# A change to a kernel

A Trainium2 kernel in Tile. Each change is traced through the code before it is run; then its result is given, and at the end why.

## The inputs

From the reference program:

~~~python
D_MODEL = 1024
BATCH = 1
SEQ = 512
DEPTH = 1
CHUNK = 128
SGU_WIDTH = D_MODEL
SGU_GROUPS = 4
SGU_GROUP_DIM = SGU_WIDTH // SGU_GROUPS
RET_HEADS = 4
RET_QK_DIM = 256
RET_V_DIM = 256
RET_WIDTH = RET_HEADS * RET_V_DIM
D_FF = 2816
ROPE_BASE = 10000.0
NORM_EPS = 1e-6
IN_WIDTHS = (SGU_WIDTH, SGU_WIDTH, RET_HEADS * RET_QK_DIM, RET_HEADS * RET_QK_DIM,
             RET_WIDTH, RET_WIDTH, D_MODEL, D_MODEL)
IN_WIDTH = sum(IN_WIDTHS)
kernel_name = "hybrid_sgu_retention_macaron_block"
_drawn_inputs = setup_inputs
def setup_inputs(seed: int = 0) -> dict:
    key = jax.random.key(seed)
    ks = jax.random.split(key, 24)
    L, D = DEPTH, D_MODEL
    def nrm(k, shape, scale):
        return jax.random.normal(k, shape, jnp.float32) * scale
    base_logit = jnp.log(2.0 ** (5.0 + jnp.arange(RET_HEADS, dtype=jnp.float32)) - 1.0)
    return {
        "x": nrm(ks[0], (BATCH, SEQ, D), 1.0),
        "ffn1_norm": 1.0 + nrm(ks[1], (L, D), 0.02),
        "ffn1_w_gate": nrm(ks[2], (L, D, D_FF), D ** -0.5),
        "ffn1_w_up": nrm(ks[3], (L, D, D_FF), D ** -0.5),
        "ffn1_w_down": nrm(ks[4], (L, D_FF, D), D_FF ** -0.5),
        "mix_norm": 1.0 + nrm(ks[5], (L, D), 0.02),
        "w_in": nrm(ks[6], (L, D, IN_WIDTH), D ** -0.5),
        "b_in": nrm(ks[7], (L, IN_WIDTH), 0.02),
        "sgu_norm_g": 1.0 + nrm(ks[8], (L, SGU_WIDTH), 0.02),
        "sgu_norm_b": nrm(ks[9], (L, SGU_WIDTH), 0.02),
        "sgu_w_s": nrm(ks[10], (L, SGU_GROUPS, CHUNK, CHUNK), CHUNK ** -0.5),
        "sgu_b_s": 1.0 + nrm(ks[11], (L, SGU_GROUPS, CHUNK), 0.1),
        "ret_decay_logit": jnp.broadcast_to(base_logit, (L, 2, RET_HEADS)) + nrm(ks[12], (L, 2, RET_HEADS), 0.05),
        "w_branch_a": nrm(ks[13], (L, SGU_WIDTH, D), SGU_WIDTH ** -0.5),
        "w_branch_b": nrm(ks[14], (L, RET_WIDTH, D), RET_WIDTH ** -0.5),
        "w_out": nrm(ks[15], (L, D, D), D ** -0.5),
        "ffn2_norm": 1.0 + nrm(ks[16], (L, D), 0.02),
        "ffn2_w_gate": nrm(ks[17], (L, D, D_FF), D ** -0.5),
        "ffn2_w_up": nrm(ks[18], (L, D, D_FF), D ** -0.5),
        "ffn2_w_down": nrm(ks[19], (L, D_FF, D), D_FF ** -0.5),
        "final_norm": 1.0 + nrm(ks[20], (D,), 0.02),
    }
def setup_inputs(seed=0):
    import zlib
    import numpy as np
    out = dict(_drawn_inputs(seed))
    spreads = {}
    factors = {'ffn1_norm': 5.317,
     'mix_norm': 3.243,
     'b_in': 3.532,
     'sgu_norm_g': 71.14,
     'sgu_norm_b': 65.517,
     'ffn2_norm': 31.209,
     'final_norm': 25.865,
     'sgu_b_s': 12.9,
     'ret_decay_logit': 4.048}
    for name, (base, spread) in spreads.items():
        noise = np.random.default_rng([zlib.crc32(name.encode()), seed]).standard_normal(out[name].shape)
        drawn = base * np.exp(spread * noise) if base else spread * noise
        out[name] = __import__('jax').numpy.asarray(drawn.astype(out[name].dtype))
    for name, factor in factors.items():
        out[name] = (out[name] * factor).astype(out[name].dtype)
    return out
~~~

## The kernel

This version passes the check below.

~~~python
from contextlib import ExitStack
import numpy as np
import concourse.bass as bass
import concourse.tile as tile
from concourse import mybir
from concourse._compat import with_exitstack
F32 = mybir.dt.float32
F32R = mybir.dt.float32r
BF16 = mybir.dt.bfloat16
AF = mybir.ActivationFunctionType
ALU = mybir.AluOpType
P = 128
WARM = 9
S = 512
D = 1024
KT = D // P
DFF = 2816
NF = DFF // P
HEADS = 4
NT = S // P
CHUNK = 128
GROUPS = 4
EPS = 1e-6
ENGINES = {mybir.EngineType.PE, mybir.EngineType.SP, mybir.EngineType.Activation, mybir.EngineType.DVE, mybir.EngineType.Pool}
EW = S + 3 * P
OFF_U, OFF_V, OFF_Q, OFF_K, OFF_VR, OFF_G, OFF_GA, OFF_GB = (i * 1024 for i in range(8))
C_G1, C_GM, C_G2, C_GF, C_B = 0, 8, 16, 24, 32
C_N = 96
R_BV, R_BVR, R_SG, R_SB, R_BS, R_DEC = 0, 1024, 2048, 3072, 4096, 4608
R_N = 4616
@with_exitstack
def block_kernel(ctx, tc, xT, wg1, wu1, wd1, w_in, wa, wb, wo, wg2, wu2, wd2, cols_d, rows_d, ws_d, cos_d, sin_d, out):
    nc = tc.nc
    act = ctx.enter_context(tc.tile_pool(name="act", bufs=60))
    wp = ctx.enter_context(tc.tile_pool(name="wp", bufs=2))
    sc = ctx.enter_context(tc.tile_pool(name="sc", bufs=6))
    sm = ctx.enter_context(tc.tile_pool(name="sm", bufs=2))
    const = ctx.enter_context(tc.tile_pool(name="const", bufs=1))
    ps = ctx.enter_context(tc.tile_pool(name="ps", bufs=8, space=bass.MemoryType.PSUM))
    dram = ctx.enter_context(tc.tile_pool(name="dram", bufs=1, space=bass.MemoryType.DRAM))
    def A(name, dt=F32R):
        return act.tile([P, S], dt, tag="act", name=name)
    def T(name):
        return sc.tile([P, S], F32, tag="t", name=name)
    def PS(name):
        return ps.tile([P, S], F32, tag="ps", name=name)
    cols = const.tile([P, C_N], F32, name="cols")
    ones = const.tile([P, P], F32, name="ones")
    nc.vector.memset(ones, 1.0)
    ones_r = const.tile([P, P], F32R, name="ones_r")
    nc.vector.tensor_copy(ones_r, ones)
    ident = const.tile([P, P], F32, name="ident")
    nc.gpsimd.memset(ident, 0.0)
    nc.gpsimd.affine_select(out=ident, in_=ident, compare_op=ALU.not_equal, fill=1.0, base=0,
                            pattern=[[-1, P]], channel_multiplier=1)
    neghalf = const.tile([P, NT], F32, name="neghalf")
    nc.vector.memset(neghalf, -0.5)
    def split(src, name, lo_pool=None):
        hi = A(name + "_hi")
        nc.scalar.copy(hi, src)
        lo = A(name + "_lo") if lo_pool is None else lo_pool.tile([P, S], F32R, tag="lo", name=name + "_lo")
        nc.vector.tensor_tensor(out=lo, in0=src, in1=hi.bitcast(F32), op=ALU.subtract)
        return hi, lo
    def load_w(w, k0, nk, c0, nc_, name):
        raw = wp.tile([P, nk, nc_], F32, tag="raw", name=name + "_raw")
        nc.sync.dma_start(
            out=raw, in_=w[k0 * P:(k0 + nk) * P, c0:c0 + nc_].rearrange("(k p) c -> p k c", p=P))
        hi = wp.tile([P, nk, nc_], F32R, tag="whi", name=name + "_whi")
        nc.scalar.copy(hi, raw)
        lo = wp.tile([P, nk, nc_], F32R, tag="wlo", name=name + "_wlo")
        nc.vector.tensor_tensor(out=lo, in0=raw, in1=hi.bitcast(F32), op=ALU.subtract)
        return hi, lo
    def mm3(o, lhi, llo, rhi, rlo, first, last):
        nc.tensor.matmul(o, lhi, rhi, start=first, stop=False)
        nc.tensor.matmul(o, lhi, rlo, start=False, stop=False)
        nc.tensor.matmul(o, llo, rhi, start=False, stop=last)
    def proj(o, wt, j, acts, first=True, last=True):
        whi, wlo = wt
        n = len(acts)
        for k, (hi, lo) in enumerate(acts):
            mm3(o, whi[:, k, j * P:(j + 1) * P], wlo[:, k, j * P:(j + 1) * P], hi, lo,
                first and k == 0, last and k == n - 1)
    class Norm:
        def __init__(self, name):
            self.name, self.acc = name, None
        def add(self, src):
            sq = T(self.name + "_sq")
            self.ins = [nc.scalar.activation(sq, src, AF.Square).ins]
            if self.acc is not None:
                self.ins.append(nc.vector.tensor_tensor(out=sq, in0=sq, in1=self.acc, op=ALU.add).ins)
            self.acc = sq
        def behind(self):
            stack = ExitStack()
            for ins in self.ins:
                stack.enter_context(tc.issue_after(ins))
            return stack
        def stats(self, n):
            pt = PS(self.name + "_pss")
            pv = pt[:, 0:2 * NT].rearrange("p (j two) -> p j two", two=2)
            for j in range(NT):
                nc.tensor.matmul(pv[:, j, :], self.acc[:, j * P:(j + 1) * P], ones[:, 0:2], start=True, stop=True)
            var = sm.tile([P, NT], F32, tag="var", name=self.name + "_var")
            nc.vector.tensor_scalar(out=var, in0=pv[:, :, 0], scalar1=1.0 / n, scalar2=EPS, op0=ALU.mult, op1=ALU.add)
            tok = sm.tile([P, NT], F32, tag="tok", name=self.name + "_tok")
            nc.gpsimd.tensor_tensor(out=tok, in0=var, in1=neghalf, op=ALU.pow)
            tok_hi = sm.tile([P, NT], F32R, tag="tok_hi", name=self.name + "_tok_hi")
            nc.vector.tensor_copy(tok_hi, tok)
            tok_lo = sm.tile([P, NT], F32, tag="tok_lo", name=self.name + "_tok_lo")
            nc.vector.tensor_tensor(out=tok_lo, in0=tok, in1=tok_hi.bitcast(F32), op=ALU.subtract)
            self.diag = []
            for part, t in (("hi", tok_hi.bitcast(F32)), ("lo", tok_lo)):
                dg = A(self.name + "_diag_" + part)
                nc.vector.tensor_tensor(
                    out=dg.rearrange("p (j i) -> p j i", i=P),
                    in0=ident.unsqueeze(1).broadcast_to([P, NT, P]),
                    in1=t.unsqueeze(2).broadcast_to([P, NT, P]), op=ALU.mult)
                self.diag.append(dg)
            return tok
        def spread(self):
            pb = PS(self.name + "_pbc")
            nc.tensor.matmul(pb, ones_r, self.diag[0], start=True, stop=False)
            nc.tensor.matmul(pb, ones_r, self.diag[1], start=False, stop=True)
            return pb
        def spread_sb(self):
            bc = A(self.name + "_bc", F32)
            nc.scalar.copy(bc, self.spread())
            return bc
    def scaled_split(x, col, name):
        g = cols[:, col:col + 1]
        hi = A(name + "_hi")
        nc.scalar.activation(hi, x, AF.Copy, scale=g)
        lo = A(name + "_lo")
        nc.vector.scalar_tensor_tensor(out=lo, in0=x, scalar=g, in1=hi.bitcast(F32), op0=ALU.mult, op1=ALU.subtract)
        return hi, lo
    started = []
    def ffn(tag, x, h, norm, wg, wu, wd, on_x, first=None, last=None, last_weights=None, aside=None):
        bc = None
        hidden = {}
        chunks = [(0, 8), (8, 8), (16, 6)]
        def weights(p):
            wgt = load_w(wg, 0, KT, p * 256, 256, f"{tag}g{p}")
            with norm.behind() if p == 0 else ExitStack():
                return wgt, load_w(wu, 0, KT, p * 256, 256, f"{tag}u{p}")
        def gate_up(p, wt):
            nonlocal bc
            pss = []
            for j in range(2):
                pg = PS(f"{tag}pg")
                proj(pg, wt[0], j, h)
                if bc is None and j == 0:
                    norm.stats(D)
                pu = PS(f"{tag}pu")
                proj(pu, wt[1], j, h)
                pss.append((pg, pu))
                if bc is None:
                    bc = norm.spread_sb()
            return pss
        def evacuate(p, pss):
            for j, (pg, pu) in enumerate(pss):
                tgt = T(f"{tag}tg")
                nc.vector.tensor_tensor(out=tgt, in0=pg, in1=bc, op=ALU.mult)
                nc.scalar.activation(tgt, tgt, AF.Silu)
                tut = T(f"{tag}tu")
                nc.vector.tensor_tensor(out=tut, in0=pu, in1=bc, op=ALU.mult)
                nc.vector.tensor_tensor(out=tut, in0=tut, in1=tgt, op=ALU.mult)
                hidden[2 * p + j] = split(tut, f"{tag}hid")
        def down(c):
            f0, nf = chunks[c]
            acts = [hidden.pop(f0 + i) for i in range(nf)]
            for mp in range(4):
                wt = load_w(wd, f0, nf, mp * 256, 256, f"{tag}d{c}_{mp}")
                pd = [PS(f"{tag}pd") for _ in range(2)]
                for j in range(2):
                    proj(pd[j], wt, j, acts[:-2], last=False)
                for j in range(2):
                    whi, wlo = wt
                    for i, (hi, lo) in enumerate(acts[-2:]):
                        k = nf - 2 + i
                        mm3(pd[j], whi[:, k, j * P:(j + 1) * P], wlo[:, k, j * P:(j + 1) * P], hi, lo, False, i == 1)
                for j in range(2):
                    m = 2 * mp + j
                    nc.vector.scalar_tensor_tensor(out=x[m], in0=pd[j], scalar=0.5, in1=x[m], op0=ALU.mult, op1=ALU.add)
                    if c == len(chunks) - 1:
                        on_x(m)
        p0 = 0
        if first is not None:
            with tc.manual_schedule(engines=ENGINES):
                pss0 = first([(PS(f"{tag}pg"), PS(f"{tag}pu")) for _ in range(2)])
                wt = weights(1)
                for k in range(KT):
                    norm.add(x[k])
                pss = gate_up(1, wt)
                for eng in (mybir.EngineType.SP, mybir.EngineType.Activation, mybir.EngineType.DVE):
                    started.append([i for i in nc.cur_bb.bb.instructions if i.engine == eng][-1])
            evacuate(0, pss0)
            evacuate(1, pss)
            p0 = 2
        for p in range(p0, NF // 2):
            wt = weights(p)
            if last is not None and p == NF // 2 - 1:
                last_w = last_weights(wd, *chunks[2])
            evacuate(p, gate_up(p, wt))
            if p == 4:
                down(0)
            if p == 6 and aside is not None:
                aside()
            if p == 8:
                down(1)
        if last is None:
            down(2)
        else:
            f0, nf = chunks[2]
            last(last_w, [hidden.pop(f0 + i) for i in range(nf)])
    x = [A(f"x{k}", F32) for k in range(KT)]
    h = []
    norm = Norm("n1")
    def first(pss):
        warm = T("warm")
        nc.vector.memset(warm[:, 0:S // 2], 0.0)
        nc.scalar.activation(neghalf, neghalf, AF.Silu)
        nc.vector.memset(neghalf, -0.5)
        pw = PS("warm")
        for _ in range(WARM):
            nc.tensor.matmul(pw, warm[:, 0:P // 2].bitcast(BF16), warm[:, 0:S // 2].bitcast(BF16), start=True, stop=True)
        for k in range(KT):
            nc.sync.dma_start(out=x[k], in_=xT[k * P:(k + 1) * P, :])
            if k == 0:
                nc.sync.dma_start(out=cols, in_=cols_d)
            raw = A("first_raw", F32)
            for i, w in enumerate((wg1, wu1)):
                nc.sync.dma_start(out=raw[:, 256 * i:256 * (i + 1)], in_=w[k * P:(k + 1) * P, 0:256])
            h.append(scaled_split(x[k], C_G1 + k, "h1"))
            whi, wlo = split(raw, "first")
            for j in range(2):
                for i in range(2):
                    js = slice(256 * i + j * P, 256 * i + (j + 1) * P)
                    mm3(pss[j][i], whi[:, js], wlo[:, js], *h[k], k == 0, k == KT - 1)
        return pss
    h2, norm2 = [], Norm("n2")
    x_dram = dram.tile([D, S], F32, name="x_dram")
    def on_x1(m):
        h2.append(scaled_split(x[m], C_GM + m, "h2"))
        norm2.add(x[m])
        nc.sync.dma_start(out=x_dram[m * P:(m + 1) * P, :], in_=x[m])
    hctx = ExitStack()
    hp = hctx.enter_context(tc.tile_pool(name="hp", bufs=1))
    cos = hp.tile([P, S], F32, name="cos")
    sin = hp.tile([P, S], F32, name="sin")
    bvr = hp.tile([P, D], F32, name="bvr")
    E = [hp.tile([P, EW], F32, name=f"E{hd}") for hd in range(HEADS)]
    def tables():
        with tc.issue_after(started[0]), tc.issue_after(started[1]), tc.issue_after(started[2]):
            nc.sync.dma_start(out=cos, in_=cos_d)
            nc.sync.dma_start(out=sin, in_=sin_d)
            nc.sync.dma_start(out=bvr, in_=rows_d[:, R_BVR:R_BVR + D].partition_broadcast(P))
            dec = hp.tile([P, 8], F32, name="dec")
            nc.sync.dma_start(out=dec, in_=rows_d[:, R_DEC:R_DEC + 8].partition_broadcast(P))
            lg = hp.tile([P, 8], F32, name="lg")
            e = hp.tile([P, 8], F32, name="lg_e")
            s1 = hp.tile([P, 8], F32, name="lg_s")
            s2 = hp.tile([P, 8], F32, name="lg_s2")
            pl = hp.tile([P, 8], F32, name="lg_p")
            nc.vector.scalar_tensor_tensor(out=e, in0=dec, scalar=-1.0, in1=dec, op0=ALU.mult, op1=ALU.min)
            nc.scalar.activation(e, e, AF.Exp)
            nc.vector.tensor_scalar(out=s1, in0=e, scalar1=2.0, scalar2=None, op0=ALU.add)
            nc.vector.reciprocal(out=s1, in_=s1)
            nc.vector.tensor_tensor(out=s1, in0=s1, in1=e, op=ALU.mult)
            nc.vector.tensor_tensor(out=s2, in0=s1, in1=s1, op=ALU.mult)
            nc.vector.memset(pl, 0.0)
            for n in range(17, 1, -2):
                nc.vector.scalar_tensor_tensor(out=pl, in0=pl, scalar=1.0 / n, in1=s2, op0=ALU.add, op1=ALU.mult)
            nc.vector.scalar_tensor_tensor(out=pl, in0=pl, scalar=1.0, in1=s1, op0=ALU.add, op1=ALU.mult)
            nc.vector.tensor_scalar(out=lg, in0=dec, scalar1=0.0, scalar2=None, op0=ALU.min)
            nc.vector.scalar_tensor_tensor(out=lg, in0=pl, scalar=-2.0, in1=lg, op0=ALU.mult, op1=ALU.add)
            dd = wp.tile([P, 2, EW], F32, tag="raw", name="dd")
            dlt, dneg = dd[:, 0, :], dd[:, 1, :]
            nc.gpsimd.iota(dlt, pattern=[[1, EW]], base=-3 * P, channel_multiplier=-1, allow_small_or_imprecise_dtypes=True)
            nc.vector.tensor_scalar(out=dneg, in0=dlt, scalar1=-1.0, scalar2=0.0, op0=ALU.mult, op1=ALU.max)
            nc.vector.tensor_scalar(out=dlt, in0=dlt, scalar1=0.0, scalar2=None, op0=ALU.max)
            for hd in range(HEADS):
                t = E[hd]
                nc.vector.tensor_scalar(out=t, in0=dlt, scalar1=lg[:, hd:hd + 1], scalar2=None, op0=ALU.mult)
                nc.vector.scalar_tensor_tensor(out=t, in0=dneg, scalar=lg[:, 4 + hd:5 + hd], in1=t, op0=ALU.mult, op1=ALU.add)
                nc.scalar.activation(t, t, AF.Exp)
    ffn("a", x, h, norm, wg1, wu1, wd1, on_x1, first, aside=tables)
    del h, x
    def bias(col):
        return cols[:, C_B + col // P:C_B + col // P + 1]
    def tok_proj(o, wt, j0, nk, j, k0, first, last):
        whi, wlo = wt
        for i in range(nk):
            k = k0 + i
            hi, lo = h2[k][0][:, j * P:(j + 1) * P], h2[k][1][:, j * P:(j + 1) * P]
            mm3(o, hi, lo, whi[:, i, :], wlo[:, i, :], first and i == 0, last and i == nk - 1)
    def tok_block(col, name, between=None):
        pv = [PS(name) for _ in range(NT)]
        for half in range(2):
            wt = load_w(w_in, 4 * half, 4, col, 512, f"{name}{half}")
            for j in range(NT):
                tok_proj(pv[j], wt, 0, 4, j, 4 * half, half == 0, half == 1)
            if half == 0 and between is not None:
                between()
        return pv
    a, r = [], []
    q0 = load_w(w_in, 0, KT, OFF_Q, 256, "q0")
    with hctx:
        bc = tok = None
        def v_pair(hp_):
            pv = tok_block(OFF_VR + 512 * hp_, "pv")
            out_ = []
            for j in range(NT):
                t = T("vt")
                nc.vector.scalar_tensor_tensor(out=t, in0=pv[j], scalar=tok[:, j:j + 1],
                                               in1=bvr[:, 512 * hp_:512 * hp_ + 512], op0=ALU.mult, op1=ALU.add)
                out_.append(split(t, "v"))
            return out_
        def rot(off, hd, name, between=None, wt=None):
            nonlocal bc
            col = off + 256 * hd
            if wt is None:
                wt = load_w(w_in, 0, KT, col, 256, f"{name}{hd}")
            tt = []
            for j in range(2):
                pq = PS(name)
                proj(pq, wt, j, h2)
                tt.append(pq)
                if j == 0 and between is not None:
                    between()
            if bc is None:
                bc = norm2.spread_sb()
            for j in range(2):
                t = T(name + "t")
                nc.vector.tensor_tensor(out=t, in0=tt[j], in1=bc, op=ALU.mult)
                tt[j] = t
            b1, b2 = bias(col), bias(col + P)
            res = []
            for j in range(2):
                c1, c2, op = (cos, sin, ALU.subtract) if j == 0 else (sin, cos, ALU.add)
                q1 = T(name + "c")
                nc.vector.scalar_tensor_tensor(out=q1, in0=tt[0], scalar=b1, in1=c1, op0=ALU.add, op1=ALU.mult)
                q2 = T(name + "s")
                nc.vector.scalar_tensor_tensor(out=q2, in0=tt[1], scalar=b2, in1=c2, op0=ALU.add, op1=ALU.mult)
                nc.vector.tensor_tensor(out=q1, in0=q1, in1=q2, op=op)
                res.append(split(q1, name))
            return res
        def scores(hd, q, k):
            pt = []
            for m in range(NT):
                po = PS("psc")
                ms = slice(m * P, (m + 1) * P)
                for d in range(2):
                    mm3(po, k[d][0][:, ms], k[d][1][:, ms], q[d][0], q[d][1], d == 0, d == 1)
                t = T("pt")
                o = 3 * P - P * m
                nc.vector.scalar_tensor_tensor(out=t, in0=po, scalar=1.0 / 16, in1=E[hd][:, o:o + S],
                                               op0=ALU.mult, op1=ALU.mult)
                pt.append(split(t, "pt"))
            return pt
        def gate_r(hd, st=None):
            col = OFF_G + 256 * hd
            wt = load_w(w_in, 0, KT, col, 256, f"g{hd}")
            res = []
            for j in range(2):
                pg = PS("pg")
                proj(pg, wt, j, h2)
                if j == 0 and st is not None:
                    r_out(st)
                t = A("g", F32)
                nc.vector.tensor_tensor(out=t, in0=pg, in1=bc, op=ALU.mult)
                nc.scalar.activation(t, t, AF.Silu, bias=bias(col + P * j))
                res.append(t)
            return res
        def pv_mm(hd, v, pt, g):
            hv = 256 * (hd % 2)
            nrm = Norm("nr")
            pr = []
            for d in range(2):
                po = PS("pr")
                vs = slice(hv + P * d, hv + P * d + P)
                for m in range(NT):
                    mm3(po, v[m][0][:, vs], v[m][1][:, vs], pt[m][0], pt[m][1], m == 0, m == NT - 1)
                nrm.add(po)
                pr.append(po)
            return nrm, pr, g
        def r_out(st):
            nrm, pr, g = st
            rbc = nrm.spread_sb()
            for d in range(2):
                t = T("rt")
                nc.vector.tensor_tensor(out=t, in0=pr[d], in1=rbc, op=ALU.mult)
                nc.vector.tensor_tensor(out=t, in0=t, in1=g[d], op=ALU.mult)
                r.append(split(t, "r"))
        def stats2():
            nonlocal tok
            tok = norm2.stats(D)
        st = v = None
        for hd in range(HEADS):
            if hd == 0:
                q = rot(OFF_Q, hd, "q", stats2, q0)
            else:
                q = rot(OFF_Q, hd, "q")
            if hd == 0:
                with norm2.behind():
                    k0 = load_w(w_in, 0, KT, OFF_K, 256, "k0")
                k = rot(OFF_K, hd, "k", wt=k0)
            else:
                k = rot(OFF_K, hd, "k")
            if hd > 0:
                st = pv_mm(hd - 1, v, pt, g)
            if hd % 2 == 0:
                v = v_pair(hd // 2)
            pt = scores(hd, q, k)
            if hd > 0:
                st[0].stats(256)
            g = gate_r(hd, st)
        del q, k
    with ExitStack() as sctx:
        gp = sctx.enter_context(tc.tile_pool(name="gp", bufs=1))
        ws = gp.tile([P, GROUPS, CHUNK], F32, name="ws")
        nc.sync.dma_start(out=ws, in_=ws_d)
        rows = {}
        for nm, off, n in (("bv", R_BV, D), ("bs", R_BS, 512)):
            t = gp.tile([P, n], F32, name=nm)
            nc.sync.dma_start(out=t, in_=rows_d[:, off:off + n].partition_broadcast(P))
            rows[nm] = t
        vv = [[None, None] for _ in range(NT)]
        stats = gp.tile([P, NT, 2, nc.vector.BN_STATS_DIM], F32, name="stats")
        for half in range(2):
            pv = tok_block(OFF_V + 512 * half, "pva", (lambda: last_st[0].stats(256)) if half == 1 else None)
            if half == 0:
                last_st = pv_mm(HEADS - 1, v, pt, g)
                del v, pt, g
            else:
                r_out(last_st)
            for j in range(NT):
                t = A("va", F32)
                nc.vector.scalar_tensor_tensor(out=t, in0=pv[j], scalar=tok[:, j:j + 1],
                                               in1=rows["bv"][:, 512 * half:512 * half + 512],
                                               op0=ALU.mult, op1=ALU.add)
                nc.scalar.activation(t, t, AF.Gelu)
                nc.vector.bn_stats(out=stats[:, j, half, :], in_=t)
                vv[j][half] = t
        sg = gp.tile([P, D], F32, name="sg")
        nc.sync.dma_start(out=sg, in_=rows_d[:, R_SG:R_SG + D].partition_broadcast(P))
        sb = gp.tile([P, D], F32, name="sb")
        nc.sync.dma_start(out=sb, in_=rows_d[:, R_SB:R_SB + D].partition_broadcast(P))
        mv = gp.tile([P, NT, 2], F32, name="mv")
        for j in range(NT):
            nc.vector.bn_aggr(out=mv[:, j, :], in_=stats[:, j])
        vr = gp.tile([P, NT], F32, name="vr")
        nc.vector.tensor_scalar(out=vr, in0=mv[:, :, 1], scalar1=EPS, scalar2=None, op0=ALU.add)
        nc.gpsimd.tensor_tensor(out=vr, in0=vr, in1=neghalf, op=ALU.pow)
        def v_norm(half):
            hs = slice(512 * half, 512 * half + 512)
            for j in range(NT):
                t = vv[j][half]
                nc.vector.tensor_scalar(out=t, in0=t, scalar1=mv[:, j, 0:1], scalar2=vr[:, j:j + 1],
                                        op0=ALU.subtract, op1=ALU.mult)
                nc.vector.tensor_tensor(out=t, in0=t, in1=sg[:, hs], op=ALU.mult)
                nc.vector.tensor_tensor(out=t, in0=t, in1=sb[:, hs], op=ALU.add)
        us = {}
        def u_pair(p):
            wt = load_w(w_in, 0, KT, OFF_U + 256 * p, 256, f"u{p}")
            for j in range(2):
                i = 2 * p + j
                pu = PS("pu")
                proj(pu, wt, j, h2)
                t = A("ut", F32)
                nc.vector.tensor_tensor(out=t, in0=pu, in1=bc, op=ALU.mult)
                nc.scalar.activation(t, t, AF.Gelu, bias=bias(OFF_U + P * i))
                us[i] = t
        def s_pair(p):
            for j in range(2):
                i = 2 * p + j
                g_ = i // 2
                po = PS("psg")
                for n in range(NT):
                    nc.tensor.matmul(po[:, n * CHUNK:(n + 1) * CHUNK],
                                     vv[n][i // 4][:, (i % 4) * P:(i % 4 + 1) * P], ws[:, g_, :],
                                     start=True, stop=True)
                t = T("st")
                nc.vector.tensor_tensor(
                    out=t.rearrange("p (n c) -> p n c", c=CHUNK),
                    in0=po.rearrange("p (n c) -> p n c", c=CHUNK),
                    in1=rows["bs"][:, g_ * CHUNK:(g_ + 1) * CHUNK].unsqueeze(1).broadcast_to([P, NT, CHUNK]),
                    op=ALU.add)
                nc.vector.tensor_tensor(out=t, in0=t, in1=us.pop(i), op=ALU.mult)
                a.append(split(t, "a"))
        u_pair(0)
        v_norm(0)
        u_pair(1)
        u_pair(2)
        s_pair(0)
        v_norm(1)
        s_pair(1)
        u_pair(3)
        s_pair(2)
        s_pair(3)
    mix = []
    for mp in range(4):
        tga = load_w(w_in, 0, KT, OFF_GA + 256 * mp, 256, f"ga{mp}")
        tgb = load_w(w_in, 0, KT, OFF_GB + 256 * mp, 256, f"gb{mp}")
        gates = []
        for off, wt in ((OFF_GA, tga), (OFF_GB, tgb)):
            for j in range(2):
                pg = PS("pgt")
                proj(pg, wt, j, h2)
                t = T("gt")
                nc.vector.tensor_tensor(out=t, in0=pg, in1=bc, op=ALU.mult)
                nc.scalar.activation(t, t, AF.Sigmoid, bias=bias(off + P * (2 * mp + j)))
                gates.append(t)
        ta = load_w(wa, 0, KT, 256 * mp, 256, f"wa{mp}")
        pas = []
        for j in range(2):
            pa = PS("pa")
            proj(pa, ta, j, a)
            nc.vector.tensor_tensor(out=gates[j], in0=pa, in1=gates[j], op=ALU.mult)
        tb = load_w(wb, 0, KT, 256 * mp, 256, f"wb{mp}")
        for j in range(2):
            pb = PS("pb")
            proj(pb, tb, j, r)
            nc.vector.tensor_tensor(out=gates[2 + j], in0=pb, in1=gates[2 + j], op=ALU.mult)
            nc.vector.tensor_tensor(out=gates[j], in0=gates[j], in1=gates[2 + j], op=ALU.add)
            mix.append(split(gates[j], "mix"))
    del a, r, h2
    x = []
    for k in range(KT):
        t = A(f"xb{k}", F32)
        nc.sync.dma_start(out=t, in_=x_dram[k * P:(k + 1) * P, :])
        x.append(t)
    h3, norm3 = [], Norm("n3")
    for mp in range(4):
        wt = load_w(wo, 0, KT, 256 * mp, 256, f"wo{mp}")
        for j in range(2):
            m = 2 * mp + j
            po = PS("po")
            proj(po, wt, j, mix)
            nc.vector.tensor_tensor(out=x[m], in0=po, in1=x[m], op=ALU.add)
            h3.append(scaled_split(x[m], C_G2 + m, "h3"))
            norm3.add(x[m])
    del mix
    lp = ctx.enter_context(tc.tile_pool(name="lp", bufs=6))
    def last_weights(wd, f0, nf):
        w = {}
        for cp in range(2):
            for k0 in range(0, nf, 3):
                raw = wp.tile([P, 3, 512], F32, tag="raw", name="last_raw")
                nc.sync.dma_start(out=raw, in_=wd[(f0 + k0) * P:(f0 + k0 + 3) * P, 512 * cp:512 * cp + 512].rearrange(
                    "(k p) c -> p k c", p=P))
                for i in range(3):
                    w[cp, k0 + i] = split(raw[:, i, :], "last", lp if cp else None)
        return w
    def last(w, acts):
        nf = len(acts)
        HS = S // 2
        nt = NT // 2
        class Half:
            def __init__(self, half):
                self.hs = slice(half * HS, (half + 1) * HS)
                self.acc = T("n4_acc")[:, 0:HS]
                self.sqs = [self.acc]
                self.xg = wp.tile([P, KT, HS], F32, tag="raw", name="n4_xg")
            def down(self, ms, split_k=True):
                pd = {m: PS("bpd")[:, 0:HS] for m in ms}
                for ks in (range(nf - 2), range(nf - 2, nf)) if split_k else (range(nf),):
                    for m in ms:
                        cs = slice((m % 4) * P, (m % 4 + 1) * P)
                        for k in ks:
                            whi, wlo = w[m // 4, k]
                            mm3(pd[m], whi[:, cs], wlo[:, cs], acts[k][0][:, self.hs], acts[k][1][:, self.hs],
                                k == 0, k == nf - 1)
                for m in ms:
                    xm = x[m][:, self.hs]
                    nc.vector.scalar_tensor_tensor(out=xm, in0=pd[m], scalar=0.5, in1=xm, op0=ALU.mult, op1=ALU.add)
                    if m == 0:
                        nc.scalar.activation(self.acc, xm, AF.Square)
                    else:
                        sq = T("n4_sq")[:, 0:HS]
                        nc.scalar.activation(sq, xm, AF.Square)
                        if m < KT - 2:
                            nc.vector.tensor_tensor(out=self.acc, in0=self.acc, in1=sq, op=ALU.add)
                        else:
                            self.sqs.append(sq)
                    nc.scalar.activation(self.xg[:, m, :], xm, AF.Copy, scale=cols[:, C_GF + m:C_GF + m + 1])
            def stats(self):
                pt = PS("n4_pss")
                pv = pt[:, 0:2 * nt].rearrange("p (j two) -> p j two", two=2)
                for j in range(nt):
                    js = slice(j * P, (j + 1) * P)
                    for i, sq in enumerate(self.sqs):
                        nc.tensor.matmul(pv[:, j, :], sq[:, js], ones[:, 0:2], start=i == 0, stop=i == 2)
                var = sm.tile([P, NT], F32, tag="var", name="n4_var")[:, 0:nt]
                nc.vector.tensor_scalar(out=var, in0=pv[:, :, 0], scalar1=1.0 / D, scalar2=EPS,
                                        op0=ALU.mult, op1=ALU.add)
                tok = sm.tile([P, NT], F32, tag="tok", name="n4_tok")[:, 0:nt]
                nc.gpsimd.tensor_tensor(out=tok, in0=var, in1=neghalf[:, 0:nt], op=ALU.pow)
                self.diag = T("n4_diag")[:, 0:HS]
                nc.vector.tensor_tensor(
                    out=self.diag.rearrange("p (j i) -> p j i", i=P), in0=ident.unsqueeze(1).broadcast_to([P, nt, P]),
                    in1=tok.unsqueeze(2).broadcast_to([P, nt, P]), op=ALU.mult)
            def store(self):
                pb = PS("n4_pbc")[:, 0:HS]
                nc.tensor.matmul(pb, ones, self.diag, start=True, stop=True)
                for m in range(0, KT, 2):
                    y = self.xg[:, m:m + 2, :]
                    nc.vector.tensor_tensor(out=y, in0=y, in1=pb.unsqueeze(1).broadcast_to([P, 2, HS]), op=ALU.mult)
                    nc.sync.dma_start(out=out[m * P:(m + 2) * P, self.hs].rearrange("(k p) c -> p k c", p=P), in_=y)
        with tc.manual_schedule(engines=ENGINES):
            h0, h1 = Half(0), Half(1)
            h0.down(range(0, 4))
            for m in range(4, KT, 2):
                h0.down(range(m, m + 2))
            h1.down(range(0, 2))
            h0.stats()
            h1.down(range(2, 4))
            h0.store()
            h1.down(range(4, 6))
            h1.down(range(6, 8), False)
            h1.stats()
            h1.store()
    ffn("b", x, h3, norm3, wg2, wu2, wd2, None, last=last, last_weights=last_weights)
def _tables():
    d = 256
    theta = (np.float32(10000.0) ** (-np.arange(0, d, 2, dtype=np.float32) / np.float32(d))).astype(np.float32)
    ang = (np.arange(S, dtype=np.float32)[:, None] * theta[None, :]).astype(np.float32)
    return np.ascontiguousarray(np.cos(ang).T), np.ascontiguousarray(np.sin(ang).T)
def kernel(x, ffn1_norm, ffn1_w_gate, ffn1_w_up, ffn1_w_down, mix_norm, w_in, b_in,
           sgu_norm_g, sgu_norm_b, sgu_w_s, sgu_b_s, ret_decay_logit,
           w_branch_a, w_branch_b, w_out, ffn2_norm, ffn2_w_gate, ffn2_w_up, ffn2_w_down,
           final_norm):
    import concourse.bacc as bacc
    from concourse.bass_utils import run_bass_kernel_spmd as run
    c = np.ascontiguousarray
    def col(v):
        return np.asarray(v).reshape(-1, P).T
    cos, sin = _tables()
    arrays = {
        "xT": c(np.asarray(x)[0].T),
        "wg1": c(ffn1_w_gate[0]), "wu1": c(ffn1_w_up[0]), "wd1": c(ffn1_w_down[0]),
        "w_in": c(w_in[0]), "wa": c(w_branch_a[0]), "wb": c(w_branch_b[0]), "wo": c(w_out[0]),
        "wg2": c(ffn2_w_gate[0]), "wu2": c(ffn2_w_up[0]), "wd2": c(ffn2_w_down[0]),
        "cols": c(np.concatenate([col(ffn1_norm), col(mix_norm), col(ffn2_norm), col(final_norm), col(b_in)], axis=1)),
        "rows": c(np.concatenate([np.asarray(b_in)[0, OFF_V:OFF_V + D], np.asarray(b_in)[0, OFF_VR:OFF_VR + D],
                                  np.asarray(sgu_norm_g)[0], np.asarray(sgu_norm_b)[0],
                                  np.asarray(sgu_b_s)[0].reshape(-1), np.asarray(ret_decay_logit)[0].reshape(-1)]))[None],
        "ws": c(np.asarray(sgu_w_s)[0].transpose(2, 0, 1)),
        "cos": cos, "sin": sin,
    }
    nc = bacc.Bacc("TRN2", target_bir_lowering=False, num_devices=1)
    args = [nc.dram_tensor(f"in_{n}", a.shape, F32, kind="ExternalInput").ap() for n, a in arrays.items()]
    out = nc.dram_tensor("out_y", (D, S), F32, kind="ExternalOutput").ap()
    with tile.TileContext(nc) as tc:
        block_kernel(tc, *args, out)
    res = run(nc, [{f"in_{n}": np.asarray(a) for n, a in arrays.items()}], core_ids=[0])
    y = res.results[0]["out_y"]
    return c(y.T)[None]
~~~

## The check

Each version is built for the chip and then run in the instruction-level simulator with its race detector on. The run must end, and the outputs must be finite and agree with the reference within bounds. A version can fail by a data race, a semaphore race, a deadlock, NaN or inf, wrong values, a read of memory that it has not written, or a refusal by the build. The simulator fills memory that was never written with NaN and refuses most reads of bytes that still belong to an earlier tile. Tile gives a tile its slot at its first write; tiles of one tag take their slots in the order in which the code first writes them, while other ready work may be reordered; a deadlock over slots is found when the kernel is built.

## Change 1, to the kernel above

~~~diff
--- before.py
+++ after.py
@@ -31,8 +31,8 @@
 @with_exitstack
 def block_kernel(ctx, tc, xT, wg1, wu1, wd1, w_in, wa, wb, wo, wg2, wu2, wd2, cols_d, rows_d, ws_d, cos_d, sin_d, out):
     nc = tc.nc
-    act = ctx.enter_context(tc.tile_pool(name="act", bufs=60))
-    wp = ctx.enter_context(tc.tile_pool(name="wp", bufs=2))
+    act = ctx.enter_context(tc.tile_pool(name="act", bufs=48))
+    wp = ctx.enter_context(tc.tile_pool(name="wp", bufs=3))
     sc = ctx.enter_context(tc.tile_pool(name="sc", bufs=6))
     sm = ctx.enter_context(tc.tile_pool(name="sm", bufs=2))
     const = ctx.enter_context(tc.tile_pool(name="const", bufs=1))
@@ -68,7 +68,9 @@
         hi = wp.tile([P, nk, nc_], F32R, tag="whi", name=name + "_whi")
         nc.scalar.copy(hi, raw)
         lo = wp.tile([P, nk, nc_], F32R, tag="wlo", name=name + "_wlo")
-        nc.vector.tensor_tensor(out=lo, in0=raw, in1=hi.bitcast(F32), op=ALU.subtract)
+        nc.scalar.activation(lo, raw, AF.Copy, scale=-1.0)
+        nc.gpsimd.dma_start(out=lo, in_=w[k0 * P:(k0 + nk) * P, c0:c0 + nc_].rearrange("(k p) c -> p k c", p=P),
+                            accum_op=ALU.add)
         return hi, lo
     def mm3(o, lhi, llo, rhi, rlo, first, last):
         nc.tensor.matmul(o, lhi, rhi, start=first, stop=False)
~~~

### Trace

1. The hunks.
- Hunk 1a: pool `act`, tag "act", goes from 60 to 48 slots of [128, 512] 4-byte elements.
- Hunk 1b: pool `wp` goes from 2 to 3 slots for each of the tags "raw", "whi", "wlo".
- Hunk 2: in `load_w`, the VectorE subtract into `lo` is replaced by a ScalarE Copy of `raw` with scale -1.0 into `lo` (F32R), then a GpSimd DMA that accumulates the F32 DRAM slice of `w` into `lo`.

2. Space, per partition. An "act" slot is 512 × 4 = 2 KiB, so 12 fewer slots free 24 KiB. "whi" and "wlo" are 8 × 256 × 4 = 8 KiB (also 4 × 512 × 4). "raw" is sized by its largest tile: `dd` is 2 × 896 × 4 = 7168 bytes, `n4_xg` 8 × 256 × 4 = 8192, so 8 KiB. One more slot for three tags adds 24 KiB. The total is unchanged.

3. Legality of hunk 2. The Trainium skill ("DMA: Bandwidth & Descriptors") states that accumulate and cast belong to the GpSimd queue, and that a float32r destination always counts as a cast. The DMA sits on `nc.gpsimd`, which satisfies both singly. Whether cast and accumulate may be combined in one DMA, the Trainium skill does not say, so a refusal is possible but not shown. The destination names each element once; each DMA has 128 × 8 runs of 1 KiB.

4. Order and values of hunk 2. The activation writes all of `lo` before the DMA reads and rewrites it; both name the tile `lo`, so Tile puts the wait between them, and the matmuls in `mm3` wait on the DMA. After the activation `lo` = -round(raw) = -`hi`; adding w gives w - `hi`, the old value. The ScalarE neighbour `nc.scalar.copy(hi, raw)` only reads `raw` as well. `raw` loses its VectorE reader and is released after ScalarE. No fault here.

5. Do 48 "act" slots hold the first FFN? Always live: `x` 8, `h` 16, `bc` 1 = 25. `hidden` gains 4 tiles per p. `if p == 4: down(0)` follows `evacuate(4)`, so p = 0..4 gives 20 tiles: 45. `down(0)` pops indices 0..7 (16 tiles), leaving 4. p = 5..8 add 16: 45 again before `down(1)`. That pops 8..15, leaving 4; p = 9, 10 add 8: 37. In `down(2)`, `h` is already dead, so `x` 8 + hidden 12 + `h2` 16 = 36. The start: x 8, h 16, up to 3 first tiles per k, 2 diag tiles; these turn over. Peak 45 fits.

6. Retention loop. Live throughout: `h2` 16, `bc` 1 = 17. `x` is stored to `x_dram` and freed.
- hd = 0: q 4, k 4, v 8, pt 8, then g 2; q and k die after `scores`. Peak 41.
- hd = 1 starts with 17 + v 8 + pt 8 + g 2 = 35. q and k add 8: 43. `pv_mm(0, ...)` reads v and pt, after which pt and (its last use being `pv_mm(1)`) not v are freed: 35. New pt 8: 43 at most. q, k die: 35. Diag 2, rbc 1, r 4, g 2 new; old g, diag, rbc die. Ends with 17 + 8 + 8 + 2 + r 4 = 39.
- hd = 2: q and k give 47. `pv_mm(1, ...)` needs only PSUM and "t" tiles, then frees v and pt: 31. New v 8: 39; pt 8: 47; q, k die: 39. Ends with 17 + 8 + 8 + 2 + r 8 = 43.
- hd = 3 starts at 43. `q = rot(OFF_Q, hd, "q")` writes 4: 47. `k = rot(OFF_K, hd, "k")` writes 4 more; the first, `k_hi`, is number 48, and `k_lo` of j = 0 finds no slot.

7. Can anything be released at that point? `h2` and `bc` are read through the `mix` loop, `r` by `proj(pb, tb, j, r)`, v by `pv_mm(3, ...)`, q by `scores(3, ...)`, which needs k. g of head 2 is read in `r_out(st)`, which first writes a later "act" tile (`rbc`). pt of head 2 is read only by `pv_mm(2, v, pt, g)`. It stands after k in the code, and allocates no "act" tile, but allocates `PS("pr")` and `T("nr_sq")`. The "ps" tiles for k are written earlier and consumed into "t", so the `pr` matmuls do not depend on the k split. Both `pr` accumulations can run: 2 banks, and all pt reads are these matmuls. Their `T` writes come later but do not gate the matmuls. pt's 8 slots are released, so this point can pass by reordering: 51 - 8 = 43.

8. Continuing hd = 3. After `pv_mm(2)`: 17 + v 8 + g 2 + r 8 + q, k 8 = 43. `hd % 2` is 1, so v stays. `scores(3, q, k)` writes 8 pt tiles. Per m it needs one "ps" bank; `pr` holds 2, so four `psc` banks fit in 8. All four matmul groups can finish before any split, releasing q and k: 35 + 8 = 43. Passes. End: 17 + v 8 + pt 8 + g 2 + r 12 = 47, with transient old g 2, diag 2, rbc 1. In `gate_r(3, st)`: base 17 + 8 + 8 + r 8 + old g 2 = 43; diag 45, rbc 46, diag die 44; r 2 gives 46, old g[0] dies 45, r 47, g[1] and rbc die 45; new g 47. Fits.

9. SGU. `pv_mm(3)` frees v and pt: 31; va 4: 35; `r_out` r 16, g dies: 37; va 8: 41 = 17 + 16 + 8. `u_pair(0..2)` add 6: 47. `s_pair(0)`, i = 0: `us.pop(0)` dies before the split: 46, +2 = 48. i = 1: 47, `a_hi` 48, `a_lo` needs slot 49. Release candidates: `vv[n][0]` dies after the `psg` matmuls for i = 0..3. Those for i = 2, 3 need only vv, `ws` and banks, so they can run early, freeing 4: 44, then `a_lo` 45. i = 2, 3: 47. `u_pair(3)` needs 49. `vv[n][1]` is released by the matmuls i = 4..7, whose "ps" tiles are first written after the `pu` tiles; both `pu` are written without "act". Six banks fit: 4 freed. 45, then i = 4..7 add one net each: 49. Check: `h2` 16 + `bc` 1 + r 16 + a 16 = 49.

10. All 49 are needed later: `h2` and `bc` by the gates at mp = 3, a and r by every mp. Gates of mp = 1..3 cannot all run early, since 16 "t" tiles exceed 6 slots and each waits on `pa`, which needs all of a. `bc` and `h2` therefore stay live, and the last `a_lo` never gets a slot.

11. Forecast. The slot count 49 > 48 holds on every schedule and should be found as a deadlock at build. A refusal of the casting accumulate DMA would come earlier but is only possible.

Verdict before the run: it deadlocks (chance of passing: 2 in 100).

### Result

The version deadlocked.

~~~text
DeadlockException: Deadlock detected!
Tile a_lo_4803 (needed by I-4804, InstTensorTensor from kernel.py::62) is waiting for a slot of tag 'act' of pool 'act' (bufs=48); all of that tag's slots are held by a_hi_4642, a_hi_4654, a_hi_4678, a_hi_4690, a_hi_4765, a_hi_4777, a_hi_4789, a_hi_4801, a_lo_4644, a_lo_4656, a_lo_4680, a_lo_4692, a_lo_4767, a_lo_4779, a_lo_4791, h2_hi_2287, h2_hi_2295, h2_hi_2349, h2_hi_2358, h2_hi_2412, h2_hi_2421, h2_hi_2475, h2_hi_2484, h2_lo_2289, h2_lo_2297, h2_lo_2351, h2_lo_2360, h2_lo_2414, h2_lo_2423, h2_lo_2477, h2_lo_2486, n2_bc_2566, r_hi_3223, r_hi_3230, r_hi_3701, r_hi_3708, r_hi_4041, r_hi_4048 [cut]
Tile gt_5127 (needed by I-5128, InstTensorTensor from kernel.py::511) is waiting for a slot of tag 't' of pool 'sc' (bufs=6); all of that tag's slots are held by gt_4845, gt_4873, gt_4901, gt_4929, gt_5099, st_4798.
Tile ga2_whi_5316 (needed by I-5317, InstTensorCopy from kernel.py::69) is waiting for a slot of tag 'whi' of pool 'wp' (bufs=3); all of that tag's slots are held by wa0_whi_4934, wa1_whi_5188, wb1_whi_5247.
Tile ga2_wlo_5318 (needed by I-5319, InstActivation from kernel.py::71) is waiting for a slot of tag 'wlo' of pool 'wp' (bufs=3); all of that tag's slots are held by wa0_wlo_4936, wa1_wlo_5190, wb1_wlo_5249.
Tile wb2_raw_5499 (needed by I-5500, InstDMACopy from kernel.py::66) is waiting for a slot of tag 'raw' of pool 'wp' (bufs=3); all of that tag's slots are held by ga2_raw_5314, gb2_raw_5321, wa2_raw_5440.
Tile pb_5283 (needed by I-5284, InstMatmult from kernel.py::76) is waiting for a slot of tag 'ps' of pool 'ps' (bufs=8); all of that tag's slots are held by pa_4939, pa_4965, pa_5193, pa_5219, pb_5252, pgt_5102, pgt_5130, pgt_5158.
If the tiles on a line above must be live at the same time, raise bufs= for their tag or give some of them another tag.
  line 654, in kernel: with tile.TileContext(nc) as tc:
~~~

## Trying a fix

Step 9 already found this: `a_lo_4803` is the 49th live tile of tag 'act', and change 1's `bufs=48` starves it. Its holder list, cut in the print, shows h2, `n2_bc`, r and a, which step 10 keeps live. Room can come from space free after `hctx`.

~~~diff
--- before.py
+++ after.py
@@ -56,6 +56,6 @@
     neghalf = const.tile([P, NT], F32, name="neghalf")
     nc.vector.memset(neghalf, -0.5)
-    def split(src, name, lo_pool=None):
-        hi = A(name + "_hi")
+    def split(src, name, lo_pool=None, hi_pool=None):
+        hi = A(name + "_hi") if hi_pool is None else hi_pool.tile([P, S], F32R, tag="hi", name=name + "_hi")
         nc.scalar.copy(hi, src)
         lo = A(name + "_lo") if lo_pool is None else lo_pool.tile([P, S], F32R, tag="lo", name=name + "_lo")
@@ -417,4 +417,6 @@
             g = gate_r(hd, st)
         del q, k
+    mctx = ExitStack()
+    ap_ = mctx.enter_context(tc.tile_pool(name="ap", bufs=2))
     with ExitStack() as sctx:
         gp = sctx.enter_context(tc.tile_pool(name="gp", bufs=1))
@@ -488,5 +490,5 @@
                     op=ALU.add)
                 nc.vector.tensor_tensor(out=t, in0=t, in1=us.pop(i), op=ALU.mult)
-                a.append(split(t, "a"))
+                a.append(split(t, "a", ap_ if p == 0 else None))
         u_pair(0)
         v_norm(0)
@@ -499,4 +501,5 @@
         s_pair(2)
         s_pair(3)
+    mixp = mctx.enter_context(tc.tile_pool(name="mixp", bufs=4))
     mix = []
     for mp in range(4):
@@ -524,5 +527,6 @@
             nc.vector.tensor_tensor(out=gates[2 + j], in0=pb, in1=gates[2 + j], op=ALU.mult)
             nc.vector.tensor_tensor(out=gates[j], in0=gates[j], in1=gates[2 + j], op=ALU.add)
-            mix.append(split(gates[j], "mix"))
+            mp_pool = mixp if mp < 2 else None
+            mix.append(split(gates[j], "mix", mp_pool, mp_pool))
     del a, r, h2
     x = []
@@ -542,4 +546,5 @@
             norm3.add(x[m])
     del mix
+    mctx.close()
     lp = ctx.enter_context(tc.tile_pool(name="lp", bufs=6))
     def last_weights(wd, f0, nf):
~~~

Two a_lo tiles leave "act", so 47 stay live. Eight mix tiles for mp = 0, 1 go to `mixp`; later ones wait until mp = 3's four gates, fitting six "t" slots, free h2 and `bc`. The new pools need 4 and 16 KiB, less than `hp` released. `last_weights` reaches 51 on paper, but the final gate_up can free h3. The hidden risks are that schedule and the casting accumulate DMA, which has not yet run. Chance of passing: 70 in 100.

The patched version passed the check.

The run confirms that the patch cures the shortage in the build and that the accumulate DMA gives agreeing values in the simulator; it was not run on a chip. All of the change stays. The two hunks, `ap` for `a` and `mixp` for `mix`, were not tested apart. In the forecast, "later ones wait" is false for the first: with 47 live, the first `mix` hi at mp = 2 takes slot 48; its lo is the one that waits.

## Why change 1 failed

A tile keeps its slot until its last use, read or write, has finished, so lists of one tag that a later loop reads whole must fit in that tag's slots together with the tile of that tag being written, unless reordering can bring those reads forward. The `mp` loop reads `h2`, `bc`, `a` and `r`; its first `pa` group already needs all of `a`, and until that group has run the gates of the later trips, which read `h2` and `bc`, cannot all get their slots, so the last `a_lo` cannot wait for a release by that loop. Before the change, `bufs=60` protected these lines.

In the `mp` loop the code's count goes on: each of the first three trips adds 4 `mix` tiles before `a` and `r` die. That is why the patch also moves the `mix` tiles of mp = 0 and 1. No run showed a second shortage by itself.

On a chip. The build stops while the instructions are being ordered, so no program exists and nothing reaches a chip.

The trace in hindsight. Steps 9 and 10 decided it. They stop at the last `a_lo`; the `mix` tiles and those of `last_weights`, which also draw on "act", were not counted in the trace. One detail of step 3 is false and does not touch the verdict: not every `load_w` DMA has 128 × 8 runs of 1 KiB, since `tok_block` loads 128 × 4 runs of 2 KiB and `down(2)` loads 128 × 6 runs of 1 KiB. Step 10 is right that `bc` and `h2` stay live, but the slots of tag "t" account directly only for `bc`; `h2` is read by the gate matmuls, which also need their weights, and the message shows `ga2_whi` waiting for a slot. The doubt of steps 3 and 11, a refusal of the casting accumulate DMA, is settled for the build and the simulator: the patched version keeps the same activation and `accum_op=ALU.add` DMA into an F32R `lo`. Its pass also agrees with the value argument of step 4. Steps 7 to 9 relied on early matmuls releasing pt, q, k and `vv` through reordering; the stall at the eighth `a_lo` is consistent with those points being passed.

To carry over. When a change lowers `bufs` of a shared tag, count the tiles that must be live together at each phase boundary, above all lists such as `h2`, `r` and `a` that a later loop reads whole on every trip. Compare that count with the new number after allowing for every release that reordering can bring forward, and carry the count on past the first shortage.
